# A change to a kernel

A Trainium2 kernel in Tile for eight cores. Each change is traced through the code before it is run; then its result is given, and at the end why.

## The reference

~~~python
import jax, jax.numpy as jnp
from jax import lax
import numpy as np
D_MODEL = 4096
BATCH = 1
SEQ = 256
DEPTH = 1
D_MIX = D_MODEL
HEAD_DIM = 128
W_A = 3 * D_MIX // 8
W_B = 5 * D_MIX // 16
W_C = D_MIX - W_A - W_B
H_A = W_A // HEAD_DIM
H_B = W_B // HEAD_DIM
CONV_WIDTH = 31
CHUNK = 128
POOL_WINDOWS = (2, 4, 8, 16)
N_POOL_GROUPS = len(POOL_WINDOWS)
C_GROUP = W_C // N_POOL_GROUPS
EPS = 1e-6
COL_WIDTHS = (W_A, W_A, W_A, W_B, W_B, W_B, W_C, W_C)
P_IN = 3 * W_A + 3 * W_B + 2 * W_C
SPLITS = (W_A, 2 * W_A, 3 * W_A, 3 * W_A + W_B, 3 * W_A + 2 * W_B, 3 * W_A + 3 * W_B, 3 * W_A + 3 * W_B + W_C)
kernel_name = "hybrid_conv_gmlp_pool_parallel_heads"
def _rmsnorm(x, g):
    xf = x.astype(jnp.float32)
    r = lax.rsqrt(jnp.mean(xf * xf, axis=-1, keepdims=True) + EPS)
    return (xf * r * g.astype(jnp.float32)).astype(x.dtype)
def _layernorm(x, g, b):
    xf = x.astype(jnp.float32)
    mu = jnp.mean(xf, axis=-1, keepdims=True)
    var = jnp.mean(jnp.square(xf - mu), axis=-1, keepdims=True)
    y = (xf - mu) * lax.rsqrt(var + EPS) * g.astype(jnp.float32) + b.astype(jnp.float32)
    return y.astype(x.dtype)
def _conformer_conv_branch(a_val, a_glu, conv_w, conv_b, ln_g, ln_b, pw):
    h = a_val * jax.nn.sigmoid(a_glu)
    h = lax.conv_general_dilated(
        h, conv_w[:, None, :].astype(h.dtype), window_strides=(1,),
        padding=[(CONV_WIDTH - 1, 0)],
        dimension_numbers=("NWC", "WIO", "NWC"),
        feature_group_count=h.shape[-1]) + conv_b
    h = jax.nn.silu(_layernorm(h, ln_g, ln_b))
    return h @ pw
def _gmlp_chunk_branch(u, v, ln_g, ln_b, ws, bias):
    b, s, c = v.shape
    u = jax.nn.gelu(u)
    v = _layernorm(jax.nn.gelu(v), ln_g, ln_b)
    vc = v.reshape(b, s // CHUNK, CHUNK, H_B, HEAD_DIM)
    ws_causal = jnp.tril(ws)
    sp = jnp.einsum('hpq,bnqhd->bnphd', ws_causal, vc) + bias.T[None, None, :, :, None]
    return u * sp.reshape(b, s, c)
def _pool_branch(c_in, c_w, c_scale):
    b, s, c = c_in.shape
    cf = c_in.astype(jnp.float32)
    cs = jnp.cumsum(cf, axis=1)
    count = jnp.arange(1, s + 1, dtype=jnp.float32)[:, None]
    diffs = []
    for gi, w in enumerate(POOL_WINDOWS):
        sl = slice(gi * C_GROUP, (gi + 1) * C_GROUP)
        csg = cs[..., sl]
        lag = jnp.pad(csg, ((0, 0), (w, 0), (0, 0)))[:, :s]
        mean = (csg - lag) / jnp.minimum(count, float(w))
        diffs.append(mean - cf[..., sl])
    d = jnp.stack(diffs, axis=2).astype(c_in.dtype)
    y = jnp.einsum('bsgc,gcd->bsgd', d, c_w).reshape(b, s, c)
    return y * c_scale
def setup_float32(seed: int = 0) -> dict:
    key = jax.random.key(0)
    ks = jax.random.split(key, 20)
    f32 = jnp.float32
    nrm = lambda k, shape, scale: jax.random.normal(k, shape, f32) * scale
    return {
        "x": nrm(ks[0], (BATCH, SEQ, D_MODEL), 1.0),
        "norm_g": 1.0 + nrm(ks[1], (DEPTH, D_MODEL), 0.02),
        "w_in": nrm(ks[2], (DEPTH, D_MODEL, P_IN), D_MODEL ** -0.5),
        "conv_w": nrm(ks[3], (DEPTH, CONV_WIDTH, W_A), CONV_WIDTH ** -0.5),
        "conv_b": nrm(ks[4], (DEPTH, W_A), 0.02),
        "a_ln_g": 1.0 + nrm(ks[5], (DEPTH, W_A), 0.02),
        "a_ln_b": nrm(ks[6], (DEPTH, W_A), 0.02),
        "a_pw": nrm(ks[7], (DEPTH, W_A, W_A), W_A ** -0.5),
        "b_ln_g": 1.0 + nrm(ks[8], (DEPTH, W_B), 0.02),
        "b_ln_b": nrm(ks[9], (DEPTH, W_B), 0.02),
        "b_ws": nrm(ks[10], (DEPTH, H_B, CHUNK, CHUNK), CHUNK ** -0.5),
        "b_bias": 1.0 + nrm(ks[11], (DEPTH, H_B, CHUNK), 0.02),
        "c_w": nrm(ks[12], (DEPTH, N_POOL_GROUPS, C_GROUP, C_GROUP), C_GROUP ** -0.5),
        "c_scale": 1.0 + nrm(ks[13], (DEPTH, W_C), 0.1),
        "w_out": nrm(ks[14], (DEPTH, D_MIX, D_MODEL), D_MIX ** -0.5),
        "final_g": 1.0 + nrm(ks[15], (D_MODEL,), 0.02),
    }
def reference_float32(x, norm_g, w_in, conv_w, conv_b, a_ln_g, a_ln_b, a_pw, b_ln_g, b_ln_b,
              b_ws, b_bias, c_w, c_scale, w_out, final_g):
    for l in range(DEPTH):
        h = _rmsnorm(x, norm_g[l])
        proj = h @ w_in[l]
        a_val, a_glu, a_gate, b_u, b_v, b_gate, c_in, c_gate = jnp.split(proj, SPLITS, axis=-1)
        ya = _conformer_conv_branch(a_val, a_glu, conv_w[l], conv_b[l], a_ln_g[l], a_ln_b[l], a_pw[l])
        ya = ya * jax.nn.silu(a_gate)
        yb = _gmlp_chunk_branch(b_u, b_v, b_ln_g[l], b_ln_b[l], b_ws[l], b_bias[l])
        yb = yb * jax.nn.silu(b_gate)
        yc = _pool_branch(c_in, c_w[l], c_scale[l])
        yc = yc * jax.nn.silu(c_gate)
        y = jnp.concatenate([ya, yb, yc], axis=-1) @ w_out[l]
        x = x + y
    return _rmsnorm(x, final_g)
_first_inputs = setup_float32
def setup_float32(seed=0):
    import zlib
    import numpy as np
    out = dict(_first_inputs(seed))
    spreads = {}
    factors = {'norm_g': 4.441,
     'conv_b': 33.108,
     'a_ln_g': 64.0,
     'a_ln_b': 64.0,
     'b_ln_g': 44.379,
     'b_ln_b': 40.729,
     'b_bias': 31.315,
     'final_g': 7.997,
     'c_scale': 4.339}
    for name, (base, spread) in spreads.items():
        noise = np.random.default_rng([zlib.crc32(name.encode()), seed]).standard_normal(out[name].shape)
        drawn = base * np.exp(spread * noise) if base else spread * noise
        out[name] = __import__('jax').numpy.asarray(drawn.astype(out[name].dtype))
    for name, factor in factors.items():
        out[name] = (out[name] * factor).astype(out[name].dtype)
    return out
_narrow_inputs = setup_float32
def setup_float32(seed=0):
    out = dict(_narrow_inputs(seed))
    wider = {'a_ln_g': 8.74,
     'a_ln_b': 9.02,
     'b_ln_g': 5.36,
     'b_ln_b': 5.35,
     'b_bias': 5.15,
     'c_scale': 5.21,
     'final_g': 3.18}
    for name, times in wider.items():
        mean = out[name].mean()
        out[name] = (mean + times * (out[name] - mean)).astype(out[name].dtype)
    return out
_drawn_inputs = setup_float32
def setup_float32(seed=0):
    import zlib
    import numpy as np
    out = dict(_drawn_inputs(seed))
    spreads = {}
    factors = {}
    for name, (base, spread) in spreads.items():
        noise = np.random.default_rng([zlib.crc32(name.encode()), seed]).standard_normal(out[name].shape)
        drawn = base * np.exp(spread * noise) if base else spread * noise
        out[name] = __import__('jax').numpy.asarray(drawn.astype(out[name].dtype))
    for name, factor in factors.items():
        out[name] = (out[name] * factor).astype(out[name].dtype)
    return out
def setup_inputs():
    return {k: jnp.asarray(v).astype(jnp.bfloat16) for k, v in setup_float32(0).items()}
def reference(**inputs):
    out = reference_float32(**{k: v.astype(jnp.float32) for k, v in inputs.items()})
    return jax.tree.map(lambda v: v.astype(jnp.bfloat16), out)
~~~

## The kernel

This version passes the check below.

~~~python
import numpy as np
import concourse.bass as bass
from concourse import mybir
from concourse.kernels.custom_comms.operand import DstId, remote_transfer
from concourse.libnrt import PhysicalAddress, get_dma_mask_from_physical, logical_to_physical_core_id
BF = mybir.dt.bfloat16
F32 = mybir.dt.float32
ACTF = mybir.ActivationFunctionType
ALU = mybir.AluOpType
AX = mybir.AxisListType
PE = mybir.EngineType.PE
PAIR = ("core_a", "core_b")
ALL8 = ("core_a", "core_b", "hbm")
EPS = 1e-6
GROUPS = [list(range(8))]
def input_shard_spec():
    return {
        "conv_w": (None, None, ALL8),
        "conv_b": (None, ALL8),
        "a_ln_g": (None, ALL8),
        "a_ln_b": (None, ALL8),
        "a_pw": (None, None, ALL8),
        "b_ln_g": (None, PAIR),
        "b_ln_b": (None, PAIR),
        "c_w": (None, PAIR, None, None),
        "c_scale": (None, PAIR),
        "w_out": (None, None, ALL8),
        "final_g": (ALL8,),
    }
def _pool_matrices():
    out = np.zeros((4, 128, 384), np.float32)
    for g, w in enumerate((2, 4, 8, 16)):
        m = np.zeros((256, 256), np.float32)
        for t in range(256):
            lo = max(0, t - w + 1)
            m[lo : t + 1, t] = 1.0 / min(t + 1, w)
            m[t, t] -= 1.0
        out[g, :, 0:256] = m[0:128, :]
        out[g, :, 256:384] = m[128:256, 128:256]
    return out
def _consts():
    c = np.zeros((128, 512), np.float32)
    c[:, 0:128] = np.eye(128)
    q = np.arange(128)
    c[:, 128:256] = (q[:, None] <= q[None, :])
    c[:, 256:384] = 1.0
    c[0:64, 384] = 1.0
    c[64:128, 385] = 1.0
    return c
def kernel(tc, ins, outs):
    nc = tc.nc
    x = ins["x"][0]
    w_in = ins["w_in"][0]
    w_out = ins["w_out"][0]
    out = outs[0][0]
    import ml_dtypes
    consb_d = nc.inline_tensor(_consts().astype(ml_dtypes.bfloat16), name="cons_bf16")
    pm_d = nc.inline_tensor(_pool_matrices().astype(ml_dtypes.bfloat16), name="pool_mats")
    from contextlib import ExitStack
    with ExitStack() as es:
        cpool = es.enter_context(tc.sbuf_pool(name="const", bufs=1))
        w1p = es.enter_context(tc.sbuf_pool(name="w1", bufs=5))
        xp = es.enter_context(tc.sbuf_pool(name="xin", bufs=4))
        wp = es.enter_context(tc.sbuf_pool(name="work", bufs=1))
        jp = es.enter_context(tc.sbuf_pool(name="junk", bufs=2))
        acc_p = es.enter_context(tc.psum_pool(name="acc", bufs=1))
        tr_p = es.enter_context(tc.psum_pool(name="trp", bufs=4))
        gAa = cpool.tile([128, 256], BF, name="gAa")
        gAb = cpool.tile([64, 256], BF, name="gAb")
        stB = cpool.tile([128, 8, 4], F32, name="stB")
        stA = cpool.tile([128, 8, 4], F32, name="stA")
        hall = cpool.tile([128, 12, 256], BF, name="hall")
        gG = cpool.tile([128, 384], BF, name="gG")
        y1a = cpool.tile([128, 8, 512], BF, name="y1a")
        y1m = cpool.tile([128, 4, 256], BF, name="y1m")
        yAa = cpool.tile([128, 8, 256], BF, name="yAa")
        yAm = cpool.tile([128, 4, 256], BF, name="yAm")
        zall0 = cpool.tile([128, 8, 257], F32, name="zall0")
        zall1 = cpool.tile([128, 8, 257], F32, name="zall1")
        zall = [zall0, zall1]
        shared = [gAa, gAb, stB, stA, hall, gG, y1a, y1m, yAa, yAm, zall0, zall1]
        es.enter_context(tc.manual_schedule())
        cc = es.enter_context(
            tc.collective(replica_groups=GROUPS, shared_outs=[b[:] for b in shared], sems=10)
        )
        def exchange(k, dsts, srcs):
            inc = 0
            for d, s, pat, sz in srcs:
                inc += cc.remote_dma_broadcast_einops(d, s, remote_sem=cc.sems[k], repeat=pat, sizes=sz)
            cc.wait_inc(cc.sems[k], inc, acquire=dsts)
        def swap(k, dsts, make, engines=16):
            n = 0
            for arm in tc.SwitchCoreId([mybir.EngineType.Pool], n=128):
                me = arm.pa.phys
                rank = arm.logical % 2
                to = logical_to_physical_core_id(arm.logical - rank + (rank ^ 1), 0, trn_type="TRN2")
                pa = PhysicalAddress.from_phys(to)
                free = [e for e in range(16) if get_dma_mask_from_physical(me, to) >> e & 1]
                pairs = make(rank)
                each = engines // len(pairs)
                trs = []
                for q, (d, s) in enumerate(pairs):
                    mine = free[q * each : (q + 1) * each]
                    assert len(mine) == each
                    trs.append(
                        remote_transfer(
                            dst_ids=[DstId(rid=pa.rid, pnc=pa.pnc)],
                            dma_engine_mask=sum(1 << e for e in mine),
                            remote_sem=cc.sems[k].sem,
                            src=s,
                            dst=d,
                        )
                    )
                n = each * len(pairs)
                cc.remote_dma_fused(trs)
            cc.wait_inc(cc.sems[k], n, acquire=dsts)
        def to_rank0(k, dst, src, slot):
            for arm in tc.SwitchCoreId([mybir.EngineType.Pool], n=256):
                node4 = arm.node_id_4
                rank = arm.logical % 8
                to = logical_to_physical_core_id(arm.logical - rank, node4, trn_type="TRN2")
                pa = PhysicalAddress.from_phys(to)
                mask = get_dma_mask_from_physical(arm.pa.phys, to)
                mask = sum(1 << e for e in [e for e in range(16) if mask >> e & 1][:8])
                cc.remote_dma_fused(
                    [
                        remote_transfer(
                            dst_ids=[DstId(rid=pa.rid, pnc=pa.pnc)],
                            dma_engine_mask=mask,
                            remote_sem=cc.sems[k].sem,
                            src=src,
                            dst=slot(rank),
                        )
                    ]
                )
                if rank == 0:
                    cc.wait_inc(cc.sems[k], 64, acquire=[dst])
        GATHER = "R p f -> S p R f"
        MIX = "R (p s) f -> S (R p) s f"
        warm = cpool.tile([128, 512], BF, name="warm")
        nc.vector.memset(warm[:], 0.0)
        def acc_pair(name, tag):
            return [acc_p.tile([128, 512], F32, name=f"{name}{t}", tag=f"{tag}{t}") for t in range(2)]
        pw_ = acc_pair("pwarm", "accB")
        for i in range(6):
            nc.tensor.matmul(pw_[0][:], lhsT=warm[:, 0:128], rhs=warm[:], start=True, stop=True)
        xch = []
        def load_x(i):
            xt = xp.tile([128, 2, 512], BF, name="xt")
            nc.sync.dma_start(out=xt[:], in_=x[:, 512 * i : 512 * i + 512].rearrange("(t p) k -> p t k", p=128))
            xch.append(xt)
        load_x(0)
        pid = nc.sync.partition_id()
        par = pid & 1
        pr = pid // 2
        consb = cpool.tile([128, 512], BF, name="consb")
        nc.scalar.dma_start(out=consb[:], in_=consb_d[:, :])
        ident = consb[:, 0:128]
        grow = cpool.tile([32, 128], BF, name="grow")
        nc.scalar.dma_start(out=grow[:], in_=ins["norm_g"][0].rearrange("(k p) -> k p", p=128))
        identf_t = cpool.tile([128, 128], F32, name="identf")
        nc.vector.tensor_copy(identf_t[:], ident)
        identf = identf_t[:]
        nhalf = cpool.tile([128, 2], F32, name="nhalf")
        nc.gpsimd.memset(nhalf[:], -0.5)
        hA = wp.tile([128, 286], F32, name="hA")
        hB = wp.tile([128, 158], BF, name="hB")
        nc.gpsimd.memset(hA[:, 0:30], 0.0)
        nc.gpsimd.memset(hB[0:64, 0:30], 0.0)
        def rpow(o, i):
            nc.gpsimd.tensor_tensor(out=o, in0=i, in1=nhalf[:, 0 : i.shape[1]], op=ALU.pow)
        crow = cpool.tile([34, 192], BF, name="crow")
        nc.gpsimd.dma_start(out=crow[0:31, 0:192], in_=ins["conv_w"][0])
        for r, nm in ((31, "conv_b"), (32, "a_ln_g"), (33, "a_ln_b")):
            nc.gpsimd.dma_start(out=crow[r : r + 1, 0:192], in_=ins[nm][:, :])
        for z_ in zall:
            nc.gpsimd.memset(z_[:], 0.0)
        w1 = []
        off1 = pr * 384 + par * 1536
        for i in range(8):
            if i > 0:
                load_x(i)
            wt = w1p.tile([128, 4, 384], BF, name="wt1", tag="w")
            nc.sync.dma_start(
                out=wt[:], in_=w_in[512 * i : 512 * i + 512, bass.ds(off1, 384)].rearrange("(k p) c -> p k c", p=128)
            )
            w1.append(wt)
        def wcols(i, off, n):
            wt = w1p.tile([128, 4, 384], BF, name="wt2", tag="w")
            nc.sync.dma_start(
                out=wt[:, :, 0:n],
                in_=w_in[512 * i : 512 * i + 512, bass.ds(off, n)].rearrange("(k p) c -> p k c", p=128),
            )
            return wt
        pw = cpool.tile([128, 12, 192], BF, name="pw")
        wo1 = cpool.tile([128, 8, 2, 512], BF, name="wo1")
        wo1m = cpool.tile([128, 4, 512], BF, name="wo1m")
        woA = cpool.tile([128, 8, 512], BF, name="woA")
        woAm = cpool.tile([128, 4, 512], BF, name="woAm")
        def dram(t, off, ap):
            return bass.AP(tensor=t.tensor, offset=t.offset + off, ap=ap)
        YB, YC = 1536, 2816
        a_pw = ins["a_pw"][0]
        late = []
        for r in range(0, 8, 2):
            late.append((woA[:, r : r + 2, :], dram(w_out, 192 * r * 512, [[512, 128], [512 * 192, 2], [1, 512]])))
        wo1_loads = []
        for j in range(2):
            for q, base in ((0, YC), (1, YB)):
                for e in range(2):
                    wo1_loads.append(
                        (
                            wo1[:, 4 * e + q : 4 * e + q + 3 : 2, j, :],
                            dram(w_out, (base + 128 * j + 640 * e) * 512, [[512, 128], [512 * 320, 2], [1, 512]]),
                        )
                    )
        smalls = []
        for r in range(8):
            ra, rb = 192 * r + 64 * (r % 2), 192 * r + 128 * (1 - r % 2)
            smalls.append((pw[16 * r : 16 * r + 16, 0:8, :], dram(a_pw, ra * 192, [[8 * 192, 16], [192, 8], [1, 192]])))
            smalls.append((pw[16 * r : 16 * r + 16, 8:12, :], dram(a_pw, rb * 192, [[4 * 192, 16], [192, 4], [1, 192]])))
        for r in range(8):
            smalls.append(
                (woAm[16 * r : 16 * r + 16, :, :], dram(w_out, (192 * r + 128) * 512, [[2048, 16], [512, 4], [1, 512]]))
            )
        for r in range(8):
            base = (YB if r % 2 else YC) + 320 * (r // 2) + 256
            smalls.append((wo1m[16 * r : 16 * r + 16, :, :], dram(w_out, base * 512, [[2048, 16], [512, 4], [1, 512]])))
        tail_loads = wo1_loads[4:]
        def load(q, n=1):
            for _ in range(min(n, len(q))):
                d, s = q.pop(0)
                nc.sync.dma_start(out=d, in_=s)
        late += wo1_loads[:4]
        w2, w3, w4 = [], [], []
        for i in range(8):
            w2.append(wcols(i, pr * 320 + (8448 - par * (8448 - 5888)), 320))
        for i in range(8):
            w3.append(wcols(i, pr * 384 + 3072 + par * (1536 - pr * 64), 384))
            load(smalls, 2)
            if i % 2 == 1:
                load(late)
        for i in range(8):
            w4.append(wcols(i, pr * 320 + (9728 - par * (9728 - 7168)), 320))
            load(smalls)
            if i % 2 == 1:
                load(late)
        load(smalls, 100)
        def psum_tr(shape, dt=BF):
            return tr_p.tile(shape, dt, name="ptr", tag="tr")
        gcol = cpool.tile([128, 32], F32, name="gcol")
        p0 = psum_tr([128, 32])
        nc.tensor.transpose(p0[:], grow[:], ident[0:32, 0:32])
        nc.vector.tensor_copy(gcol[:], p0[:])
        xT = cpool.tile([128, 32, 256], BF, name="xT")
        ss = wp.tile([128, 2, 8], F32, name="ss")
        acc1 = acc_pair("acc1", "accA")
        M1 = (0, 256, 128)
        def x_transposes(i):
            pt = psum_tr([128, 4, 256])
            for k in range(4):
                for t in range(2):
                    nc.tensor.transpose(
                        pt[:, k, 128 * t : 128 * t + 128], xch[i][:, t, 128 * k : 128 * k + 128], ident
                    )
            for t in range(2):
                jk = jp.tile([128, 512], BF, name="jk", tag="jk")
                nc.scalar.activation(jk[:], xch[i][:, t, :], ACTF.Square, accum_out=ss[:, t, i : i + 1])
            return pt
        pidv = nc.vector.partition_id()
        parv = pidv & 1
        npar = 1 - parv
        even = (pidv // 2) * 2
        partner = even + npar
        ccol = cpool.tile([128, 2, 34], F32, name="ccol")
        diag = cpool.tile([128, 31, 128], BF, name="diag")
        def conv_rows():
            crow2 = cpool.tile([34, 256], BF, name="crow2")
            nc.vector.tensor_copy(crow2[:, 0:128], crow[:, bass.ds(parv * 64, 128)])
            for d in (128, 192):
                nc.vector.tensor_copy(crow2[:, d : d + 64], crow[:, bass.ds(npar * 128, 64)])
            ps = []
            for h in range(2):
                p1 = psum_tr([128, 34])
                nc.tensor.transpose(p1[:], crow2[:, 128 * h : 128 * h + 128], ident[0:34, 0:34])
                ps.append(p1)
            return ps
        def conv_cols(ps):
            for h, p1 in enumerate(ps):
                nc.vector.tensor_scalar(ccol[:, h, 0:31], p1[:, 0:31], 0.5, None, op0=ALU.mult)
                nc.vector.tensor_copy(ccol[:, h, 31:34], p1[:, 31:34])
        def build_diag(lo, hi):
            for k in range(lo, min(hi, 31)):
                nc.scalar.activation(diag[:, k, :], ident, ACTF.Copy, scale=ccol[:, 1, k : k + 1])
        def p1_chunk(i):
            for k in range(4):
                kt = 4 * i + k
                for m in range(3):
                    nc.tensor.matmul(
                        acc1[m // 2][:, 256 * (m % 2) : 256 * (m % 2) + 256],
                        lhsT=w1[i][:, k, M1[m] : M1[m] + 128],
                        rhs=xT[:, kt, :],
                        start=(kt == 0 and m != 1),
                        stop=(kt == 31),
                        skip_group_check=True,
                    )
        pt = x_transposes(0)
        def x_evict(i, pt):
            nc.vector.tensor_tensor(
                out=xT[:, 4 * i : 4 * i + 4, :],
                in0=pt[:],
                in1=gcol[:, 4 * i : 4 * i + 4].unsqueeze(2).to_broadcast([128, 4, 256]),
                op=ALU.mult,
            )
        for i in range(7):
            x_evict(i, pt)
            pt = x_transposes(i + 1)
            if i == 6:
                ssum = wp.tile([128, 2], F32, name="ssum")
                nc.vector.reduce_sum(ssum[:], ss[:], axis=AX.X)
                rcol = cpool.tile([128, 2], F32, name="rcol")
                nc.vector.tensor_scalar(ssum[:], ssum[:], 1.0 / 4096, EPS, op0=ALU.mult, op1=ALU.add)
                rpow(rcol[:], ssum[:])
            if i == 3:
                rows = conv_rows()
            p1_chunk(i)
            if i == 3:
                conv_cols(rows)
            if i >= 4:
                build_diag(2 * (i - 4), 2 * (i - 3))
        prb = psum_tr([128, 256], F32)
        for t in range(2):
            nc.tensor.matmul(
                prb[:, 128 * t : 128 * t + 128],
                lhsT=rcol[:, t : t + 1].to_broadcast([128, 128]),
                rhs=identf,
                start=True,
                stop=True,
            )
        x_evict(7, pt)
        build_diag(6, 31)
        p1_chunk(7)
        rbc = cpool.tile([128, 256], F32, name="rbc")
        nc.vector.tensor_copy(rbc[:], prb[:])
        def token_phase(ws_, acc, n, lo=0, hi=8):
            for i in range(lo, hi):
                order = [(k, t) for k in range(4) for t in range(2)] if i < 7 else [(k, t) for t in range(2) for k in range(4)]
                for k, t in order:
                    kt = 4 * i + k
                    nc.tensor.matmul(
                        acc[t][:, 0:n],
                        lhsT=xT[:, kt, 128 * t : 128 * t + 128],
                        rhs=ws_[i][:, k, 0:n],
                        start=(kt == 0),
                        stop=(kt == 31),
                    )
        own = wp.tile([128, 2, 512], BF, name="own")
        for h in range(2):
            nc.vector.tensor_tensor(
                out=own[0:64, h, 256:512], in0=acc1[1][64 * h : 64 * h + 64, 0:256],
                in1=rbc[64 * h : 64 * h + 64, :], op=ALU.mult,
            )
        nc.vector.tensor_tensor(
            out=own[:, :, 0:256],
            in0=acc1[0][:].rearrange("p (h f) -> p h f", h=2),
            in1=rbc[:].unsqueeze(1).to_broadcast([128, 2, 256]),
            op=ALU.mult,
        )
        swap(
            0, [gAa[:], gAb[:]],
            lambda r: [(gAa[:], own[:, 1 - r, 0:256]), (gAb[:], own[0:64, 1 - r, 256:512])],
        )
        pidg = nc.gpsimd.partition_id()
        pm = cpool.tile([128, 384], BF, name="pm")
        nc.gpsimd.dma_start(out=pm[:], in_=pm_d[bass.ds(pidg // 2, 1), :, :].rearrange("o p t -> p (o t)"))
        ws = cpool.tile([128, 5, 128], BF, name="ws")
        brow = cpool.tile([5, 128], BF, name="brow")
        WS_SLOT = {0: 0, 2: 1, 4: 2, 1: 3, 3: 4}
        h0 = ((pidg // 2) * 5) // 2
        h1 = ((pidg // 2) * 5 + 1) // 2
        for lo, n, h in ((0, 3, h0), (3, 2, h1)):
            nc.gpsimd.dma_start(out=ws[:, lo : lo + n, :], in_=ins["b_ws"][0][bass.ds(h, n), :, :].rearrange("o p q -> p o q"))
            nc.gpsimd.dma_start(out=brow[lo : lo + n, :], in_=ins["b_bias"][0][bass.ds(h, n), :])
        lngB = cpool.tile([128, 320], BF, name="lngB")
        lnbB = cpool.tile([128, 320], BF, name="lnbB")
        cscB = cpool.tile([128, 320], BF, name="cscB")
        fgB = cpool.tile([128, 512], BF, name="fgB")
        cw = cpool.tile([80, 4, 320], BF, name="cw")
        nc.gpsimd.dma_start(out=cw[:], in_=ins["c_w"][0, 0].rearrange("(k p) c -> p k c", p=80))
        nc.gpsimd.dma_start(out=lngB[:], in_=ins["b_ln_g"][:, :].to_broadcast([128, 320]))
        nc.gpsimd.dma_start(out=lnbB[:], in_=ins["b_ln_b"][:, :].to_broadcast([128, 320]))
        nc.gpsimd.dma_start(out=cscB[:], in_=ins["c_scale"][:, :].to_broadcast([128, 320]))
        xres = cpool.tile([128, 2, 512], BF, name="xres")
        va = wp.tile([128, 2, 256], BF, name="va")
        vb = wp.tile([64, 2, 256], BF, name="vb")
        nc.vector.tensor_copy(va[:, bass.ds(parv, 1), :], own[:, bass.ds(parv, 1), 0:256])
        nc.vector.tensor_copy(vb[:, bass.ds(parv, 1), :], own[0:64, bass.ds(parv, 1), 256:512])
        nc.vector.tensor_copy(vb[:, bass.ds(npar, 1), :], gAb[:].unsqueeze(1))
        nc.vector.tensor_copy(va[:, bass.ds(npar, 1), :], gAa[:].unsqueeze(1))
        sgA = wp.tile([128, 256], F32, name="sgA")
        sgB = wp.tile([64, 256], F32, name="sgB")
        nc.scalar.activation(sgA[:], va[:, 1, :], ACTF.Tanh, scale=0.5)
        nc.scalar.activation(sgB[:], vb[:, 1, :], ACTF.Tanh, scale=0.5)
        nc.vector.scalar_tensor_tensor(hA[:, 30:286], sgA[:], 1.0, va[:, 0, :], op0=ALU.add, op1=ALU.mult)
        nc.vector.scalar_tensor_tensor(hB[0:64, 30:158], sgB[:, 0:128], 1.0, vb[:, 0, 0:128], op0=ALU.add, op1=ALU.mult)
        nc.vector.scalar_tensor_tensor(hB[64:128, :], sgB[:, 98:256], 1.0, vb[:, 0, 98:256], op0=ALU.add, op1=ALU.mult)
        cA = wp.tile([128, 256], F32, name="cA")
        cB = wp.tile([128, 128], F32, name="cB")
        cA2 = wp.tile([128, 256], F32, name="cA2")
        def conv_taps(lo, hi):
            for k in range(lo, hi):
                acc = cA if k % 2 == 0 else cA2
                if k == 0:
                    nc.vector.tensor_scalar(
                        acc[:], hA[:, 0:256], ccol[:, 0, 0:1], ccol[:, 0, 31:32], op0=ALU.mult, op1=ALU.add
                    )
                elif k == 1:
                    nc.vector.tensor_scalar(acc[:], hA[:, 1:257], ccol[:, 0, 1:2], None, op0=ALU.mult)
                else:
                    nc.vector.scalar_tensor_tensor(
                        acc[:], hA[:, k : k + 256], ccol[:, 0, k : k + 1], acc[:], op0=ALU.mult, op1=ALU.add
                    )
            if hi == 31:
                nc.vector.tensor_tensor(out=cA[:], in0=cA[:], in1=cA2[:], op=ALU.add)
        conv_taps(0, 20)
        acc2 = acc_pair("acc2", "accB")
        token_phase(w2, acc2, 320)
        cin = wp.tile([128, 2, 320], BF, name="cin")
        gv = wp.tile([128, 2, 320], F32, name="gv")
        stb = wp.tile([128, 4], F32, name="stb")
        for t in range(2):
            nc.scalar.activation(cin[:, t, :], acc2[t][:, 0:320], ACTF.Copy, scale=rcol[:, t : t + 1])
        for t in range(2):
            nc.scalar.activation(
                gv[:, t, :], acc2[t][:, 0:320], ACTF.Gelu_apprx_tanh, scale=rcol[:, t : t + 1],
                accum_out=stb[:, t : t + 1],
            )
            jk = jp.tile([128, 320], F32, name="jk", tag="jk")
            nc.scalar.activation(jk[:], gv[:, t, :], ACTF.Square, accum_out=stb[:, 2 + t : 3 + t])
        exchange(1, [stB[:]], [(stB[:], stb[:], GATHER, None)])
        acc3 = acc_pair("acc3", "accA")
        token_phase(w3, acc3, 384, 0, 1)
        wsT = cpool.tile([128, 5, 128], BF, name="wsT")
        p2 = psum_tr([128, 5, 128])
        for j in range(5):
            nc.tensor.transpose(p2[:, j, :], ws[:, j, :], ident)
        nc.vector.tensor_tensor(
            out=wsT[:], in0=p2[:], in1=consb[:, 128:256].unsqueeze(1).to_broadcast([128, 5, 128]), op=ALU.mult
        )
        bcol = cpool.tile([128, 5], F32, name="bcol")
        p3 = psum_tr([128, 5])
        nc.tensor.transpose(p3[:], brow[:], ident[0:5, 0:5])
        for j in range(5):
            nc.vector.tensor_copy(bcol[:, j : j + 1], p3[:, WS_SLOT[j] : WS_SLOT[j] + 1])
        token_phase(w3, acc3, 384, 1, 2)
        dT = wp.tile([80, 4, 256], BF, name="dT")
        for m in range(4):
            pd = psum_tr([80, 256], F32)
            nc.tensor.matmul(pd[:], lhsT=cin[:, 0, 80 * m : 80 * m + 80], rhs=pm[:, 0:256], start=True, stop=False)
            nc.tensor.matmul(
                pd[:, 128:256], lhsT=cin[:, 1, 80 * m : 80 * m + 80], rhs=pm[:, 256:384], start=False, stop=True
            )
            nc.scalar.activation(dT[:, m, :], pd[:], ACTF.Copy)
        token_phase(w3, acc3, 384, 2, 3)
        pcB = psum_tr([128, 128], F32)
        for k in range(31):
            nc.tensor.matmul(pcB[:], lhsT=diag[:, k, :], rhs=hB[:, k : k + 128], start=(k == 0), stop=(k == 30))
        conv_taps(20, 31)
        cAb = wp.tile([128, 2, 256], BF, name="cAb")
        cBb = wp.tile([128, 2, 128], BF, name="cBb")
        nc.scalar.activation(cAb[:, 0, :], cA[:], ACTF.Copy)
        nc.scalar.activation(cAb[:, 1, :], cA[:], ACTF.Square)
        nc.scalar.activation(cB[:], pcB[:], ACTF.Identity, bias=ccol[:, 1, 31:32])
        token_phase(w3, acc3, 384, 3, 4)
        nc.scalar.activation(cBb[:, 0, :], cB[:], ACTF.Copy)
        nc.scalar.activation(cBb[:, 1, :], cB[:], ACTF.Square)
        bsum = wp.tile([128, 4], F32, name="bsum")
        nc.vector.reduce_sum(bsum[:], stB[:, 1:8:2, :].rearrange("p r f -> p f r"), axis=AX.X)
        bmu = wp.tile([128, 2], F32, name="bmu")
        bvar = wp.tile([128, 2], F32, name="bvar")
        nc.vector.tensor_scalar(bmu[:], bsum[:, 0:2], 1.0 / 1280, None, op0=ALU.mult)
        nc.vector.tensor_tensor(out=bvar[:], in0=bmu[:], in1=bmu[:], op=ALU.mult)
        nc.vector.scalar_tensor_tensor(bvar[:], bsum[:, 2:4], 1.0 / 1280, bvar[:], op0=ALU.mult, op1=ALU.subtract)
        nc.vector.tensor_scalar(bvar[:], bvar[:], 0.0, EPS, op0=ALU.max, op1=ALU.add)
        rpow(bvar[:], bvar[:])
        psA = psum_tr([128, 4], F32)
        for a in range(2):
            nc.tensor.matmul(
                psA[:, 2 * a : 2 * a + 2], lhsT=cBb[:, a, :], rhs=consb[:, 384:386],
                start=(a == 0), stop=False, skip_group_check=True,
            )
            for t in range(2):
                nc.tensor.matmul(
                    psA[:, 2 * a + t : 2 * a + t + 1], lhsT=cAb[:, a, 128 * t : 128 * t + 128],
                    rhs=consb[:, 256:257], start=False, stop=True, skip_group_check=True,
                )
        sta = wp.tile([128, 4], F32, name="sta")
        nc.vector.tensor_copy(sta[:], psA[:])
        exchange(3, [stA[:]], [(stA[:], sta[:], GATHER, None)])
        token_phase(w3, acc3, 384, 4, 7)
        asum = wp.tile([128, 4], F32, name="asum")
        nc.vector.reduce_sum(asum[:], stA[:].rearrange("p r f -> p f r"), axis=AX.X)
        amv = wp.tile([128, 2, 2], F32, name="amv")
        nc.vector.tensor_scalar(amv[:, 0, :], asum[:, 0:2], 1.0 / 1536, None, op0=ALU.mult)
        nc.vector.tensor_tensor(out=amv[:, 1, :], in0=amv[:, 0, :], in1=amv[:, 0, :], op=ALU.mult)
        nc.vector.scalar_tensor_tensor(
            amv[:, 1, :], asum[:, 2:4], 1.0 / 1536, amv[:, 1, :], op0=ALU.mult, op1=ALU.subtract
        )
        nc.vector.tensor_scalar(amv[:, 1, :], amv[:, 1, :], 0.0, EPS, op0=ALU.max, op1=ALU.add)
        rpow(amv[:, 1, :], amv[:, 1, :])
        vn = wp.tile([128, 2, 320], BF, name="vn")
        nc.vector.scalar_tensor_tensor(bmu[:], bmu[:], -1.0, bvar[:], op0=ALU.mult, op1=ALU.mult)
        for t in range(2):
            nc.scalar.activation(
                gv[:, t, :], gv[:, t, :], ACTF.Identity, scale=bvar[:, t : t + 1], bias=bmu[:, t : t + 1]
            )
        nc.gpsimd.tensor_tensor(
            out=gv[:], in0=gv[:], in1=lngB[:].unsqueeze(1).to_broadcast([128, 2, 320]), op=ALU.mult
        )
        nc.gpsimd.tensor_tensor(
            out=vn[:], in0=gv[:], in1=lnbB[:].unsqueeze(1).to_broadcast([128, 2, 320]), op=ALU.add
        )
        psB = psum_tr([128, 2, 256], F32)
        for a in range(2):
            for t in range(2):
                nc.tensor.matmul(
                    psB[:, a, 128 * t : 128 * t + 128],
                    lhsT=amv[:, a, t : t + 1].to_broadcast([128, 128]), rhs=identf, start=True, stop=True,
                )
        mu = psB[:, 0, :]
        var = psB[:, 1, :]
        nc.vector.tensor_tensor(out=cA[:], in0=cA[:], in1=mu, op=ALU.subtract)
        nc.vector.tensor_tensor(out=cA[:], in0=cA[:], in1=var, op=ALU.mult)
        for hlf in range(2):
            ps_ = slice(64 * hlf, 64 * hlf + 64)
            ts_ = slice(128 * hlf, 128 * hlf + 128)
            nc.vector.tensor_tensor(out=cB[ps_, :], in0=cB[ps_, :], in1=mu[ps_, ts_], op=ALU.subtract)
            nc.vector.tensor_tensor(out=cB[ps_, :], in0=cB[ps_, :], in1=var[ps_, ts_], op=ALU.mult)
        hnA = wp.tile([128, 256], BF, name="hnA")
        hnB = wp.tile([64, 256], BF, name="hnB")
        nc.scalar.activation(hnA[:], cA[:], ACTF.Silu, scale=ccol[:, 0, 32:33], bias=ccol[:, 0, 33:34])
        for hlf in range(2):
            ps_ = slice(64 * hlf, 64 * hlf + 64)
            nc.scalar.activation(
                hnB[:, 128 * hlf : 128 * hlf + 128], cB[ps_, :], ACTF.Silu,
                scale=ccol[ps_, 1, 32:33], bias=ccol[ps_, 1, 33:34],
            )
        exchange(
            4,
            [hall[:]],
            [
                (hall[:, 0:8, :], hnA[:], MIX, {"s": 8}),
                (hall[:, 8:12, :], hnB[:], MIX, {"s": 4}),
            ],
        )
        token_phase(w3, acc3, 384, 7, 8)
        g3 = wp.tile([128, 2, 2, 192], BF, name="g3")
        for t in range(2):
            nc.scalar.activation(
                g3[:, :, t, :], acc3[t][:, 0:384].rearrange("p (h c) -> p h c", h=2), ACTF.Silu, scale=rcol[:, t : t + 1]
            )
        swap(2, [gG[:]], lambda r: [(gG[:], g3[:, 1, :, :].rearrange("p t c -> p (t c)"))])
        gu = wp.tile([128, 2, 320], F32, name="gu")
        for t in range(2):
            nc.scalar.activation(gu[:, t, :], acc3[t][:, 0:320], ACTF.Gelu_apprx_tanh, scale=rcol[:, t : t + 1])
        dum = wp.tile([128, 1], F32, name="dum")
        nc.scalar.activation(dum[:], rcol[:, 0:1], ACTF.Silu)
        acc4 = acc_pair("acc4", "accB")
        token_phase(w4, acc4, 320, 0, 1)
        token_phase(w4, acc4, 320, 1, 2)
        ybr = wp.tile([128, 2, 640], F32, name="ybr")
        for t in range(2):
            pyc = psum_tr([128, 320], F32)
            for q in range(4):
                nc.tensor.matmul(
                    pyc[:], lhsT=dT[:, q, 128 * t : 128 * t + 128], rhs=cw[:, q, :], start=(q == 0), stop=(q == 3)
                )
            nc.vector.tensor_tensor(out=ybr[:, 0, 320 * t : 320 * t + 320], in0=pyc[:], in1=cscB[:], op=ALU.mult)
        for t in range(2):
            psp = psum_tr([128, 320], F32)
            for j in range(5):
                nc.tensor.matmul(
                    psp[:, 64 * j : 64 * j + 64], lhsT=wsT[:, WS_SLOT[j], :], rhs=vn[:, t, 64 * j : 64 * j + 64],
                    start=True, stop=True,
                )
            yb = wp.tile([128, 320], F32, name=f"yb{t}")
            nc.vector.tensor_tensor(
                out=yb[:].rearrange("p (j d) -> p j d", d=64),
                in0=psp[:].rearrange("p (j d) -> p j d", d=64),
                in1=bcol[:].unsqueeze(2).to_broadcast([128, 5, 64]),
                op=ALU.add,
            )
            nc.vector.tensor_tensor(out=ybr[:, 1, 320 * t : 320 * t + 320], in0=yb[:], in1=gu[:, t, :], op=ALU.mult)
        ga = wp.tile([128, 2, 384], BF, name="ga")
        nc.vector.tensor_copy(ga[:, 0, :], g3[:, 0, :, :].rearrange("p t c -> p (t c)"))
        nc.vector.tensor_copy(ga[:, 1, :], gG[:])
        token_phase(w4, acc4, 320, 2, 3)
        def y_transpose(dst, src, lo, n, act=False):
            pt = psum_tr([128, 256])
            for t in range(2):
                nc.tensor.transpose(pt[0:n, 128 * t : 128 * t + 128], src[:, t, lo : lo + n], ident)
            if act:
                nc.scalar.activation(dst, pt[0:n, :], ACTF.Copy)
            else:
                nc.vector.tensor_copy(dst, pt[0:n, :])
        ya = wp.tile([128, 2, 192], BF, name="ya")
        for t in range(2):
            pya = psum_tr([128, 192], F32)
            for s in range(12):
                nc.tensor.matmul(
                    pya[:], lhsT=hall[:, s, 128 * t : 128 * t + 128], rhs=pw[:, s, :], start=(s == 0), stop=(s == 11)
                )
            nc.vector.tensor_tensor(
                out=ya[:, t, :], in0=pya[:],
                in1=ga[:, bass.ds(parv, 1), 192 * t : 192 * t + 192].rearrange("p o f -> p (o f)"), op=ALU.mult,
            )
        token_phase(w4, acc4, 320, 3, 4)
        yAT = wp.tile([128, 256], BF, name="yAT")
        yATm = wp.tile([64, 256], BF, name="yATm")
        y_transpose(yAT[:], ya, 0, 128)
        y_transpose(yATm[:], ya, 128, 64)
        exchange(6, [yAa[:], yAm[:]], [(yAa[:], yAT[:], GATHER, None), (yAm[:], yATm[:], MIX, {"s": 4})])
        token_phase(w4, acc4, 320, 4, 8)
        g4 = wp.tile([128, 2, 320], F32, name="g4")
        y1 = wp.tile([128, 2, 320], BF, name="y1")
        for t in range(2):
            nc.scalar.activation(g4[:, t, :], acc4[t][:, 0:320], ACTF.Silu, scale=rcol[:, t : t + 1])
            nc.vector.tensor_tensor(
                out=y1[:, t, :],
                in0=ybr[:, bass.ds(parv, 1), 320 * t : 320 * t + 320].rearrange("p o f -> p (o f)"),
                in1=g4[:, t, :], op=ALU.mult,
            )
        y1T = wp.tile([128, 2, 256], BF, name="y1T")
        y1Tm = wp.tile([64, 256], BF, name="y1Tm")
        accz = acc_pair("accz", "accA")
        ga_ = [(yAa[:, r, :], woA[:, r, :]) for r in range(8)] + [(yAm[:, q, :], woAm[:, q, :]) for q in range(4)]
        gb_ = [(y1a[:, r, 0:256], wo1[:, r, 0, :]) for r in range(8)]
        gc_ = [(y1a[:, r, 256:512], wo1[:, r, 1, :]) for r in range(8)]
        gc_ += [(y1m[:, q, :], wo1m[:, q, :]) for q in range(4)]
        steps = [(t, yw) for t in range(2) for yw in ga_] + [(t, yw) for t in range(2) for yw in gb_ + gc_]
        accz1b = acc_p.tile([128, 256], F32, name="accz1b", tag="accB0")
        halves = [[(accz[0][:], 0, 512)], [(accz[1][:, 0:256], 0, 256), (accz1b[:], 256, 512)]]
        def w_out_steps(lo, hi):
            for q in range(lo, hi):
                t, (yt, wt) = steps[q]
                for acc, c0, c1 in halves[t]:
                    nc.tensor.matmul(
                        acc, lhsT=yt[:, 128 * t : 128 * t + 128], rhs=wt[:, c0:c1], start=(q in (0, 12)), stop=False,
                    )
                    if q in (43, 63):
                        nc.tensor.matmul(acc, lhsT=ident, rhs=xres[:, t, c0:c1], start=False, stop=True)
        w_out_steps(0, 4)
        y_transpose(y1Tm[:], y1, 256, 64)
        for j in range(2):
            y_transpose(y1T[:, j, :], y1, 128 * j, 128, act=(j == 1))
        exchange(
            5, [y1a[:], y1m[:]],
            [(y1m[:], y1Tm[:], MIX, {"s": 4}), (y1a[:], y1T[:].rearrange("p j t -> p (j t)"), GATHER, None)],
        )
        nc.scalar.dma_start(out=xres[:], in_=x[:, bass.ds(nc.scalar.partition_id() * 512, 512)].rearrange("(t p) c -> p t c", p=128))
        for d, sr in tail_loads:
            nc.scalar.dma_start(out=d, in_=sr)
        nc.scalar.dma_start(out=fgB[:], in_=ins["final_g"][:].unsqueeze(0).to_broadcast([128, 512]))
        w_out_steps(4, 64)
        for t in range(2):
            zs = wp.tile([128, 257], F32, name=f"zs{t}")
            sq = wp.tile([128, 2], F32, name=f"sq{t}")
            zb = zs[:, 0:256].bitcast(BF)
            for q, (acc, c0, c1) in enumerate(halves[t]):
                jk = jp.tile([128, 512], F32, name="jk", tag="jk")
                nc.scalar.activation(jk[:, c0:c1], acc, ACTF.Square, accum_out=sq[:, q : q + 1])
            for acc, c0, c1 in reversed(halves[t]):
                nc.vector.tensor_tensor(out=zb[:, c0:c1], in0=acc, in1=fgB[:, c0:c1], op=ALU.mult)
            if t == 0:
                nc.vector.tensor_copy(zs[:, 256:257], sq[:, 0:1])
            else:
                nc.vector.tensor_tensor(out=zs[:, 256:257], in0=sq[:, 0:1], in1=sq[:, 1:2], op=ALU.add)
            to_rank0(7 + t, zall[t][:], zs[:], lambda r, t=t: zall[t][:, r, :])
        for t in range(2):
            zz = wp.tile([128, 1], F32, name=f"zz{t}")
            nc.vector.reduce_sum(zz[:], zall[t][:, :, 256:257].rearrange("p r f -> p f r"), axis=AX.X)
            nc.vector.tensor_scalar(zz[:], zz[:], 1.0 / 4096, EPS, op0=ALU.mult, op1=ALU.add)
            rpow(zz[:], zz[:])
            for c in range(4):
                o = w1p.tile([128, 2, 512], BF, name="o", tag="w")
                nc.vector.tensor_scalar(
                    o[:], zall[t][:, 2 * c : 2 * c + 2, 0:256].bitcast(BF), zz[:], None, op0=ALU.mult
                )
                nc.sync.dma_start(
                    out=out[128 * t : 128 * t + 128, 1024 * c : 1024 * c + 1024],
                    in_=o[:].rearrange("p r f -> p (r f)"),
                )
~~~

## The check

Each version is built for the chip and then run in the instruction-level simulator with its race detector on. The run must end, and the outputs must be finite and agree with the reference within bounds. A version can fail by a data race, a semaphore race, a deadlock, NaN or inf, wrong values, a read of memory that it has not written, or a refusal by the build. The simulator fills memory that was never written with NaN and refuses most reads of bytes that still belong to an earlier tile. Tile gives a tile its slot at its first write; tiles of one tag take their slots in the order in which the code first writes them, while other ready work may be reordered; a deadlock over slots is found when the kernel is built.

## Change 1, to the kernel above

~~~diff
--- before.py
+++ after.py
@@ -226,7 +226,6 @@
         for r in range(8):
             base = (YB if r % 2 else YC) + 320 * (r // 2) + 256
             smalls.append((wo1m[16 * r : 16 * r + 16, :, :], dram(w_out, base * 512, [[2048, 16], [512, 4], [1, 512]])))
-        tail_loads = wo1_loads[4:]
         def load(q, n=1):
             for _ in range(min(n, len(q))):
                 d, s = q.pop(0)
@@ -246,6 +245,8 @@
             if i % 2 == 1:
                 load(late)
         load(smalls, 100)
+        wo1_late = wo1_loads[4:]
+        load(wo1_late, 4)
         def psum_tr(shape, dt=BF):
             return tr_p.tile(shape, dt, name="ptr", tag="tr")
         gcol = cpool.tile([128, 32], F32, name="gcol")
@@ -658,35 +659,48 @@
             [(y1m[:], y1Tm[:], MIX, {"s": 4}), (y1a[:], y1T[:].rearrange("p j t -> p (j t)"), GATHER, None)],
         )
         nc.scalar.dma_start(out=xres[:], in_=x[:, bass.ds(nc.scalar.partition_id() * 512, 512)].rearrange("(t p) c -> p t c", p=128))
-        for d, sr in tail_loads:
-            nc.scalar.dma_start(out=d, in_=sr)
         nc.scalar.dma_start(out=fgB[:], in_=ins["final_g"][:].unsqueeze(0).to_broadcast([128, 512]))
         w_out_steps(4, 64)
-        for t in range(2):
+        def send_z(t):
             zs = wp.tile([128, 257], F32, name=f"zs{t}")
             sq = wp.tile([128, 2], F32, name=f"sq{t}")
             zb = zs[:, 0:256].bitcast(BF)
-            for q, (acc, c0, c1) in enumerate(halves[t]):
+            def square(q):
+                acc, c0, c1 = halves[t][q]
                 jk = jp.tile([128, 512], F32, name="jk", tag="jk")
-                nc.scalar.activation(jk[:, c0:c1], acc, ACTF.Square, accum_out=sq[:, q : q + 1])
-            for acc, c0, c1 in reversed(halves[t]):
+                nc.scalar.activation(jk[:, c0:c1], acc, ACTF.Square, scale=1.0 / 64, accum_out=sq[:, q : q + 1])
+            def weigh(q):
+                acc, c0, c1 = halves[t][q]
                 nc.vector.tensor_tensor(out=zb[:, c0:c1], in0=acc, in1=fgB[:, c0:c1], op=ALU.mult)
             if t == 0:
-                nc.vector.tensor_copy(zs[:, 256:257], sq[:, 0:1])
+                square(0)
+                weigh(0)
+                nc.vector.tensor_scalar(zs[:, 256:257], sq[:, 0:1], EPS / 8, None, op0=ALU.add)
             else:
-                nc.vector.tensor_tensor(out=zs[:, 256:257], in0=sq[:, 0:1], in1=sq[:, 1:2], op=ALU.add)
-            to_rank0(7 + t, zall[t][:], zs[:], lambda r, t=t: zall[t][:, r, :])
-        for t in range(2):
+                square(0)
+                weigh(1)
+                square(1)
+                weigh(0)
+                nc.vector.scalar_tensor_tensor(
+                    zs[:, 256:257], sq[:, 0:1], EPS / 8, sq[:, 1:2], op0=ALU.add, op1=ALU.add
+                )
+            to_rank0(7 + t, zall[t][:], zs[:], lambda r: zall[t][:, r, :])
+        def z_scale(t):
             zz = wp.tile([128, 1], F32, name=f"zz{t}")
             nc.vector.reduce_sum(zz[:], zall[t][:, :, 256:257].rearrange("p r f -> p f r"), axis=AX.X)
-            nc.vector.tensor_scalar(zz[:], zz[:], 1.0 / 4096, EPS, op0=ALU.mult, op1=ALU.add)
             rpow(zz[:], zz[:])
-            for c in range(4):
+            return zz
+        def z_out(t, zz):
+            for lo, hi in ((0, 1), (1, 2), (2, 4), (4, 6), (6, 8)):
                 o = w1p.tile([128, 2, 512], BF, name="o", tag="w")
-                nc.vector.tensor_scalar(
-                    o[:], zall[t][:, 2 * c : 2 * c + 2, 0:256].bitcast(BF), zz[:], None, op0=ALU.mult
+                n = hi - lo
+                nc.vector.tensor_scalar(o[:, 0:n, :], zall[t][:, lo:hi, 0:256].bitcast(BF), zz[:], None, op0=ALU.mult)
+                nc.sync.dma_start(
+                    out=out[128 * t : 128 * t + 128, 512 * lo : 512 * hi],
+                    in_=o[:, 0:n, :].rearrange("p r f -> p (r f)"),
                 )
-                nc.sync.dma_start(
-                    out=out[128 * t : 128 * t + 128, 1024 * c : 1024 * c + 1024],
-                    in_=o[:].rearrange("p r f -> p (r f)"),
-                )
+        send_z(0)
+        zz0 = z_scale(0)
+        send_z(1)
+        z_out(0, zz0)
+        z_out(1, z_scale(1))
~~~

### Trace

1. The hunks, in order.
 - Hunk 1 drops `tail_loads = wo1_loads[4:]`.
 - Hunk 2 adds `wo1_late = wo1_loads[4:]` and `load(wo1_late, 4)` on the sync queue, after `load(smalls, 100)`; it touches `wo1`.
 - Hunk 3a drops the four scalar-queue loads of `wo1` after exchange 5.
 - Hunk 3b puts the tail in `send_z(t)`. It uses `zs`, `sq`, `jk` (tag jk, 2 slots), the PSUM tiles in `halves[t]` and semaphores 7 and 8. Square gains `scale=1.0 / 64`, and column 256 of `zs` gains `EPS / 8`.
 - Hunk 3c, `z_scale(t)`, drops the line with `1.0 / 4096, EPS`.
 - Hunk 3d, `z_out`, uses five pieces per t instead of four (tag "w", 5 slots).
 - Hunk 3e sets a new order: send 0, scale 0, send 1, out 0, out 1.

2. Is all of `wo1` still loaded? `wo1_loads` has 2 x 2 x 2 = 8 entries, the first four with j = 0 and the last four with j = 1. `late` holds 4 `woA` loads plus `wo1_loads[:4]`, 8 in all. It is drained once at each odd i in the w3 and w4 loops, 4 + 4 = 8 times. `load(wo1_late, 4)` pops the other four. For j = 1, q and e in {0, 1}, the slots `4*e+q` and `4*e+q+2` cover {0,2}, {4,6}, {1,3}, {5,7}. Every `wo1[:, r, 1, :]` that `gc_` reads is therefore written, and earlier in program order than before.

3. Can the sync queue stall on the moved loads? They stand behind the last `wcols` loads, which wait for "w" slots released by `token_phase`. None of those matmuls needs the j = 1 half of `wo1`; its first reader is `gc_` in `w_out_steps`, after token phase w4. The next sync DMAs are the output stores. No cycle arises. The destination `wo1` is a const tile with no earlier tenant, so no slot is at stake.

4. The "w" slots in the tail. `o` is [128, 2, 512] bf16, 2048 bytes, inside the 3072-byte slot. Ten `o` tiles pass through 5 slots, each freed when its store lands. Stores depend only on the Vector write that precedes them, so the sixth tile waits for the first store and proceeds. The pairs (0,1), (1,2), (2,4), (4,6), (6,8) cover ranks 0 to 7, and columns `512*lo : 512*hi` reach 4096. With n = 1, `o[:, 0:1, :]` gives 512 columns on both sides. Coverage is exact.

5. PSUM in `send_z`. For t = 0, ScalarE squares and VectorE weighs the same bank, accA0. For t = 1 the order is `square(0)` on accA1, `weigh(1)` on accB0, `square(1)` on accB0, `weigh(0)` on accA1. Could two engines meet in one bank? The Trainium skill's PSUM page says that even two reads collide in one bank and quadrant. Tile serializes any same-bank pair of two engines within a tile, so `square(1)` waits for `weigh(1)` and `weigh(0)` waits for `square(0)`. The new order allows overlap across different banks only. The three `jk` tiles rotate through two slots in order.

6. The arithmetic on the receiving core. Square of `acc/64` is acc²/4096, and `accum_out` sums it over the columns. Each rank adds `EPS / 8` once: t = 0 through `tensor_scalar`, t = 1 through `scalar_tensor_tensor` as sq0 + EPS/8 + sq1. Eight ranks sum to mean + EPS, as in the old form. Operands are fp32 SBUF columns with immediate scalars, legal on VectorE. `zs` column 256 is written before `to_rank0` sends it.

7. Does the new order deadlock rank 0? `send_z(0)` makes Pool on rank 0 wait for 64 on semaphore 7 (8 ranks x 8 engines). `z_scale(0)` then holds VectorE until that acquire, and `send_z(1)` comes after. Other ranks have no `wait_inc` in their arm, since it stands under `if rank == 0:`, so their sends for t = 0 need nothing from rank 0's later work. Rank 0's own t = 0 send precedes its wait. The count is met. Semaphore 8 is separate. No cycle.

8. What do ranks 1 to 7 compute? `z_scale` and `z_out` stand outside any switch on rank, so every core runs them. `to_rank0` targets `arm.logical - rank`, so only rank 0's `zall[t]` receives data. On the other seven the only writer of `zall` is `for z_ in zall: nc.gpsimd.memset(z_[:], 0.0)`. The added `EPS / 8` sits in the local `zs` and leaves for rank 0; it never enters the local `zall`.

9. Following that on rank 1, t = 0: `reduce_sum` over eight zeros gives `zz` = 0. The old line `tensor_scalar(zz[:], zz[:], 1.0 / 4096, EPS, ...)` would make it 1e-6, whose power -0.5 is 1000, and 0 x 1000 = 0 is finite. The new code goes directly to `rpow(zz[:], zz[:])`, which is 0 to the power -0.5, or +inf. Then `z_out` multiplies `zall` zeros by inf: 0 x inf = NaN in `o`, stored to `out` on that core.

10. Could something make that value positive on ranks 1 to 7? There is no clamp between `reduce_sum` and `rpow`, `nhalf` is -0.5 everywhere, and `slot(rank)` only names an address on rank 0. The inf is certain on seven cores on every schedule.

11. Does the check see it? In the passing version those cores store zeros, which could not agree with the reference, so the value comparison evidently rests on rank 0's output, and that one is right by step 6. The check nevertheless demands finite outputs, and the inf appears in `zz` and NaN in `o` and `out` of seven simulated cores. Whether only rank 0's output is inspected for finiteness is not printed, which leaves some doubt.

12. Weighing. The moved loads, slots, banks, order and semaphores close. The one fault is the EPS moved to the sending side: cores that receive nothing take the inverse root of exactly zero. It is certain, comes at the first `rpow` in the tail, and precedes any comparison of values. The forecast is inf, then NaN, on ranks 1 to 7.

Verdict before the run: it produces NaN or inf (chance of passing: 12 in 100).

### Result

The version produced NaN or inf.

~~~text
concourse.bass_interp.WorkerFailure: Worker process crashed during simulation: 2 (exit code 1), 3 (exit code 1), 4 (exit code 1), 5 (exit code 1), 6 (exit code 1), 7 (exit code 1), 8 (exit code 1)
Worker 2 raised bass_rust.NonfiniteError: zz0_1741 has 128 nonfinite elements, 100%
(The other workers' errors are in this exception's `raised`, and on stderr.)
~~~

## Trying a fix

Step 9 found this fault. `zz0_1741`, 128 of 128 elements on worker 2, is that step's `zz` after `rpow`; workers 2 to 8 are likely ranks 1 to 7. A positive seed in column 256 of `zall` cures both t and keeps the epsilon with the senders.

~~~diff
--- before.py
+++ after.py
@@ -175,5 +175,6 @@
             nc.gpsimd.dma_start(out=crow[r : r + 1, 0:192], in_=ins[nm][:, :])
         for z_ in zall:
-            nc.gpsimd.memset(z_[:], 0.0)
+            nc.gpsimd.memset(z_[:, :, 0:256], 0.0)
+            nc.gpsimd.memset(z_[:, :, 256:257], EPS / 8)
         w1 = []
         off1 = pr * 384 + par * 1536
~~~

Ranks 1 to 7 now sum eight seeds of EPS / 8 to 1e-6, the power gives about 1000, and the zero data stays zero, as in the passing version. On rank 0 all eight slots, column 256 included, are overwritten by the sends. The two memsets cover disjoint bytes of the same tile, early on Pool. The risk left is a fault in the reordered tail that the crash hid; steps 2 to 7 speak against one. Chance of passing: 86 in 100.

The patched version passed the check.

The run confirms that positive arguments for the inverse root, in both tiles, are enough under the check; it was not run on a chip. The patch cures the fault: seven ranks again hold finite scales and zero data. It adds one Pool memset per tile and gives up no part of the change. Adding EPS in `z_scale` instead of in the senders should also mend it (not run). The two memset lines were tested only together.

## Why change 1 failed

The rule that decides the case, that a nonfinite intermediate tile which later code reads, as `z_out` reads `zz`, can stop the run even on a core whose output does not count, is read from the message and the passing run. Before the change, the local line `tensor_scalar(zz[:], zz[:], 1.0 / 4096, EPS, ...)` also gave the cores whose `zall` stays zero a positive argument, 1e-6; without it they raise 0 to the power -0.5.

On a chip the inf and NaN would stay in seven unused outputs (not run), so only the checker objects.

The trace in hindsight. Steps 8 to 10 decided it, and they hold.

Step 7 is false where it says "makes Pool on rank 0 wait for 64 on semaphore 7": `cc.wait_inc` there executes nothing and holds no engine; later accesses to `zall[t]` wait for the count. Its conclusion of no cycle stands, and 8 x 8 = 64 is right.

Step 11's doubt is settled: finiteness is checked on cores other than rank 0, and already at the intermediate tile `zz0`. The NaN of step 9 was not reached; the simulator stopped at `zz0`. The patched version passes with the rest of the change in place, so the moved loads, the five output pieces and the new order hold under this check.

To carry over. When a constant such as EPS moves from the receiver of a reduction to its senders, check the cores that run the same tail but receive nothing: what the reduction makes of their initial fill must still be a legal argument for the function that follows, here the inverse root.
